# A change to a kernel

A Trainium2 kernel in raw Bass. Each change is traced through the code before it is run; then its result is given, and at the end why.

## The inputs

From the reference program:

~~~python
D_MODEL = 1024
BATCH = 1
SEQ = 1024
DEPTH = 2
DEC_BATCH = 8
DEC_SEQ = 1
PAST_LEN = 2048
PAGE_SIZE = 128
HEAD_DIM = 64
CONV_WIDTH = 256
CONV_K = 3
MLA_HEADS = 8
Q_RANK = 256
KV_RANK = 128
QK_NOPE = 64
QK_ROPE = 32
V_DIM = 64
ROPE_THETA = 10000.0
Q_BLOCK = 128
MLSTM_HEADS = 4
MLSTM_DH = 64
MLSTM_WIDTH = MLSTM_HEADS * MLSTM_DH
MLSTM_CHUNK = 64
MIX_WIDTH = CONV_WIDTH + MLA_HEADS * V_DIM + MLSTM_WIDTH
N_MIX_HEADS = MIX_WIDTH // HEAD_DIM
N_IN = 3 * CONV_WIDTH + Q_RANK + KV_RANK + QK_ROPE + 4 * MLSTM_WIDTH + 2 * MLSTM_HEADS
N_GROUPS = 4
EXPERTS_PER_GROUP = 8
N_EXPERTS = N_GROUPS * EXPERTS_PER_GROUP
TOP_K = 2
D_EXPERT = 256
MOE_BLOCK = 128
D_PLE = 256
DN_ALPHA = (2 * DEPTH) ** 0.25
DN_BETA = (8 * DEPTH) ** -0.25
LN_EPS = 1e-5
RMS_EPS = 1e-6
kernel_name = "hymba_conv_mla_mlstm_hmoe_step"
~~~

The reference program's inputs, by name, type and shape:

~~~text
x_prompt: float32 [1, 1024, 1024]
x_sample: float32 [8, 1, 1024]
cache_ckv: float32 [2, 160, 128, 128]
cache_krope: float32 [2, 160, 128, 32]
state_conv: float32 [2, 8, 2, 256]
state_mlstm_C: float32 [2, 8, 4, 64, 64]
state_mlstm_n: float32 [2, 8, 4, 64]
state_mlstm_m: float32 [2, 8, 4]
page_table: int32 [8, 16]
p_prompt: float32 [2, 1, 1024, 256]
p_sample: float32 [2, 8, 1, 256]
ln0_g: float32 [1024]
ln0_b: float32 [1024]
w_in: float32 [2, 1024, 2216]
conv_w: float32 [2, 3, 256]
q_norm_g: float32 [2, 256]
w_uq: float32 [2, 256, 768]
kv_norm_g: float32 [2, 128]
w_ukv: float32 [2, 128, 1024]
mlstm_gate_b: float32 [2, 8]
mix_norm_g: float32 [2, 1024]
w_out: float32 [2, 1024, 1024]
ln1_g: float32 [2, 1024]
ln1_b: float32 [2, 1024]
w_group: float32 [2, 1024, 4]
b_group: float32 [2, 4]
w_expert: float32 [2, 1024, 32]
b_expert: float32 [2, 32]
e_gate: float32 [2, 32, 1024, 256]
e_up: float32 [2, 32, 1024, 256]
e_down: float32 [2, 32, 256, 1024]
w_pe: float32 [2, 256, 1024]
w_pg: float32 [2, 1024, 1024]
ln2_g: float32 [2, 1024]
ln2_b: float32 [2, 1024]
~~~

## The kernel

This version passes the check below. Parts that the changes do not touch are left out, as marked.

~~~python
from contextlib import ExitStack, nullcontext
import concourse.bass as bass
from concourse import mybir
F32 = mybir.dt.float32
I32 = mybir.dt.int32
ALU = mybir.AluOpType
ACT = mybir.ActivationFunctionType
AX = mybir.AxisListType
ds = bass.ds
P = 128
D = 1024
KC = D // P
SEQ, DECB, PAST = 1024, 8, 2048
DEPTH = 2
TP = SEQ // P
NT = TP + 1
# ... lines 17 to 19 left out
CONVW, QR, KVR, ROPE, NOPE, VD = 256, 256, 128, 32, 64, 64
H, QK = 8, 96
HALF = ROPE // 2
NH, DH, MW = 4, 64, 256
# ... lines 24 to 28 left out
NE, NG, EPG, DE = 32, 4, 8, 256
DPLE = 256
ALPHA = (2 * DEPTH) ** 0.25
LN_EPS, RMS_EPS = 1e-5, 1e-6
SCALE = float(QK) ** -0.5
PAGES, PAGE = PAST // P, P
NEG = -1e30
# ... lines 36 to 42 stand in the diff
XROWS = REST + 2 * (SEQ + DECB) + P
# ... lines 44 to 51 left out
        self.eng, self.sem, self.base, self.steps, self.n = eng, sem, turn * steps, steps, 0
    def did(self, ins):
        self.n += 1
        ins.then_inc(self.sem, 1)
# ... lines 56 to 59 left out
class Phase:
# ... lines 61 to 70 left out
    def sb(self, name, shape, dt=F32):
        return self.ctx.enter_context(self.nc.sbuf_tensor(self.fresh(name), shape, dt))
    def ps(self, name, shape, dt=F32):
        return self.ctx.enter_context(self.nc.psum_tensor(self.fresh(name), shape, dt))
    def sem(self, name):
        s = self.ctx.enter_context(self.nc.semaphore(self.fresh(name)))
        self.sems.append(s.num)
        return s
# ... lines 79 to 90 left out
def rows(t, n=P):
    return ds(t * P, n)
def of_layer(ap, layer):
    inner = "abcd"[:len(ap.shape) - 1]
    return ap[ds(layer, 1)].rearrange(f"l {' '.join(inner)} -> (l {inner[0]}) {' '.join(inner[1:])}")
# ... lines 96 to 110 left out
        self.nc, self.ph = ph.nc, ph
# ... lines 112 to 127 left out
    def load(self, eng, d, layer, first, count, phase, sem=None):
# ... lines 129 to 136 left out
SROWS, SGROUPS = 32, 4
# ... lines 138 to 161 left out
    w_tok, row = d["sb_weight"], d["sb_row"]
# ... lines 163 to 166 left out
        xT = ph.sb("pj_xT", [P, 2, KC, P])
# ... lines 168 to 189 left out
        sq = ph.sb("mp_sq", [P, QR])
# ... lines 191 to 211 left out
        ones = ph.sb("ml_ones", [NH, P])
# ... lines 213 to 221 left out
        kind = lambda k: rows4[ROWS_OF[k]:ROWS_OF[k] + NH, :]
        ib = ph.sb("ml_ib", [NH, P])
        cols = ph.sb("ml_cols", [P, 4 * NH + 2])
# ... lines 225 to 255 left out
        e_out, d_out, s_done, s_out, u_done, st_out, intra_done, inter_done, inter_out, intra_out = (
            ph.sem(n) for n in ("e_out", "d_out", "s_done", "s_out", "u_done", "st_out", "intra_done", "inter_done", "inter_out", "intra_out"))
# ... lines 258 to 397 left out
                def rows_turned(t):
                    u = t - 2
                    pe.wait_ge(o_ready, t + 1)
                    if u >= 0:
                        pe.wait_ge(q_out, 2 * u + 2)
                        pe.wait_ge(k_out, 2 * u + 2)
                    elif t:
                        pe.wait_ge(xT_ready, 2 * t)
                    for c in range(KC):
                        last = pe.transpose(f[4 + c // 4][:, (c % 4) * P:(c % 4 + 1) * P], o[:, t % 2, c::KC], ident[:, :])
                        if c % 4 == 3:
                            last.then_inc(turned, 1)
# ... lines 410 to 935 left out
    order = {n: i for i, n in enumerate(n for n in range(len(units)) if finished(n))}
# ... lines 937 to 941 left out
        probs, pT = wide[0:2], wide[2:4]
# ... lines 943 to 953 left out
        tp_done, copied = ph.sem2("tp_done"), ph.sem2("copied")
# ... lines 955 to 1183 left out
        self.C = ph.sb("ms_C", [P, VR, DH])
# ... lines 1185 to 1202 left out
WGU_B, WD_B = 2 * KC * DE * 4, 2 * D * 4
SLOT_B = WGU_B + WD_B
ROW_B = D * 4
R_HT = 0
R_WPG = R_HT + NT * ROW_B
R_WPE = R_WPG + KC * ROW_B
R_PT = R_WPE + 2 * ROW_B
R_PP = R_PT + 2048
R_SIG = R_PP + 2048
R_WR = R_SIG + 2 * ROW_B
R_LOW = R_WR + KC * (4 + 32) * 4
R_B1 = R_LOW
R_SQ = R_B1 + ROW_B
R_WOUT = R_SQ + ROW_B
# ... lines 1217 to 1219 left out
R_END = R_G1 + ROW_B
FIXED_TOP = 229344
SCOLS = D // SGROUPS
# ... lines 1223 to 1227 left out
        place = Place(nc, FIXED_TOP - R_END)
        self.place = place
# ... lines 1230 to 1281 left out
    place = {r: n for n, r in enumerate(SA_ROUNDS)}
    with Phase(nc) as ph:
        S = ph.sb("sa_S", [P, 2, SK])
# ... lines 1285 to 1289 left out
        pT = ph.sb("sa_pT", [P, NCH, P])
# ... lines 1291 to 1295 left out
        on = ph.sb("sa_on", [P, 2, KVR])
# ... lines 1297 to 1306 left out
        prep, q_ready, tp_done, out_dve, out_act = (ph.sem(n) for n in ("prep", "q_ready", "tp_done", "out_dve", "out_act"))
# ... lines 1308 to 1545 left out
class Place:
    def __init__(self, nc, base):
# ... lines 1548 to 1555 stand in the diff
    return (sum(TURNS[:e + 1]) - 1) * UNIT // P
def experts_of(q):
    units = [e for e in range(NE) for _ in range(TURNS[e])]
# ... lines 1559 to 1565 left out
def mix_route_experts(nc, d, layer, ident, step, out):
    w_tok, dx = d["sb_weight"], d["sb_row"]
    wout, mixg, y, g1, y_loaded = out.wout, out.mixg, out.y, out.g1, out.y_loaded
    place = out.place
    with Phase(nc) as ph:
        h1 = ph.sb("h1", [P, NT, D])
# ... lines 1572 to 1586 left out
        before = ph.sb("ro_before", [P, P])
        ones = ph.sb("ro_ones", [P, P])
        part = ph.sb("ro_part", [P, 1])
# ... lines 1590 to 1600 left out
        OS = ph.sb("ro_OS", [P, NT, NE])
# ... lines 1602 to 1611 left out
        key = ph.sb("ro_key", [P, NE])
        cap = ph.sb("ro_cap", [P, NE])
        late = ph.sb("ro_late", [P, NE])
        order = ph.sb("ro_order", [P, NE])
# ... lines 1616 to 1618 left out
        tx = ph.sb("ro_tx", [P, NE])
        ty = ph.sb("ro_ty", [P, NE])
# ... lines 1621 to 1631 left out
        hT = place.at("op_hT", R_HT, [P, NT, KC, P])
        wpg = place.at("op_wpg", R_WPG, [P, KC, D])
        wpe = place.at("op_wpe", R_WPE, [P, 2, D])
        pT = place.at("op_pT", R_PT, [P, 2, 2, P])
        pp = place.at("op_p", R_PP, [P, 2, DPLE])
        sig = place.at("op_sig", R_SIG, [P, 2, D])
        wr = place.at("op_wr", R_WR, [P, KC, NR])
        b1 = place.at("op_b1", R_B1, [P, D])
        sq = place.at("op_sq", R_SQ, [P, D])
        among = place.at("ro_among", R_SQ, [P, NE, NE])
# ... lines 1642 to 1658 stand in the diff
        typ, tph = (four(0), four(1)), (four(4), four(5))
        op, lp, lb = (bank[2], bank[3]), bank[6], bank[7]
# ... lines 1661 to 1668 stand in the diff
        y_ready, ty_done, ty_dve, ty_act, o_done = (ph.sem(n) for n in ("y_ready", "ty_done", "ty_dve", "ty_act", "o_done"))
        x_ready, var_ready, xd_done, h1_ready = (ph.sem(n) for n in ("x_ready", "var_ready", "xd_done", "h1_ready"))
        th_done, th_dve, th_act, l_done, fold_steps, lT_ready, lb_done, l_ready = (
            ph.sem(n) for n in ("th_done", "th_dve", "th_act", "l_done", "fold_steps", "lT_ready", "lb_done", "l_ready"))
        pt_done, pT_ready, g_done, e_done = (ph.sem(n) for n in ("pt_done", "pT_ready", "g_done", "e_done"))
        sig_done, mul_done, base_ready = (ph.sem(n) for n in ("sig_done", "mul_done", "base_ready"))
        r_steps, r_act, r_pe, r_ready = (ph.sem(n) for n in ("r_steps", "r_act", "r_pe", "r_ready"))
# ... lines 1676 to 1681 stand in the diff
        y_all_done, tp_done, xT_dve, gu_done = (ph.sem(n) for n in ("y_all_done", "tp_done", "xT_dve", "gu_done"))
        sil_done, h_ready, ht_done, hT_ready, y_done = (ph.sem(n) for n in ("sil_done", "h_ready", "ht_done", "hT_ready", "y_done"))
        y_dve, rest_ended, last_rows = ph.sem("y_dve"), ph.sem("rest_ended"), d["sw"]["last_rows"]
        rest_free, rest_in, rest_tp, rest_xT, rest_gu, rest_sil, rest_h = (
            ph.sem(n) for n in ("rest_free", "rest_in", "rest_tp", "rest_xT", "rest_gu", "rest_sil", "rest_h"))
        rest_ht, rest_hT, rest_y, rest_out, rest_stored = (ph.sem(n) for n in ("rest_ht", "rest_hT", "rest_y", "rest_out", "rest_stored"))
# ... lines 1688 to 1692 left out
        RS = QUADS % 2
        with nc.Block() as block:
            @block.sync
            def _(sp):
# ... lines 1697 to 1705 left out
                for t in range(NT - 2):
# ... lines 1707 to 1713 left out
                    if t == SAMPLE_PARTS:
                        sp.wait_ge(s_ready, 1)
                        sp.dma_start(d["Y"][SEQ:SEQ + DECB, CONVW + H * VD:].rearrange("b (q n) -> b q n", n=VR), ysm[:, :]).then_inc(s_out, 16)
                        sp.dma_start(of_layer(d["C_s"], layer).rearrange("r (g m) -> (r g) m", g=VG), step.C[:, :, :].rearrange("p v n -> p (v n)")).then_inc(s_out, 16)
                        sp.dma_start(of_layer(d["n_s"], layer), n1[0:P:VG, :]).then_inc(s_out, 16)
                        sp.dma_start(of_layer(d["m_s"], layer).rearrange("(r o) -> r o", o=1), msc[0:P:VG, 10:11]).then_inc(s_out, 16)
                    if t == 2:
                        for buf, src in ((wpe[:, :, :].rearrange("p k n -> p (k n)"), of_layer(d["w_pe"], layer).rearrange("(p k) n -> p (k n)", k=2)),
                                         (idx[:, :], d["c_idx"]), (valid[:, :], d["c_valid"]), (before[:, :], d["c_before"]), (part[:, :], d["c_part"])):
# ... lines 1723 to 1737 stand in the diff
                sp.wait_ge(turn_ready, 1)
# ... lines 1739 to 1743 left out
                sp.wait_ge(r_ready, 2)
                sp.dma_start(tab[:, :].rearrange("o (b n) -> o b n", n=4), tabp[:, :]).then_inc(tab_loaded, 16)
                sp.wait_ge(scattered, SCATTERS * (layer + 1))
# ... lines 1747 to 1772 stand in the diff
                sp.wait_ge(y_all_done, QUADS)
                for b in rest_turns(sp, used):
# ... lines 1775 to 1781 stand in the diff
                    sp.dma_start(wd[0][:, :].rearrange("p k n -> p (k n)"),
                                 d["e_down"][ds(layer, 1), ds(e, 1)].rearrange("l e (p k) n -> (l e p) (k n)", k=2)).then_inc(rest_in, 16)
# ... lines 1784 to 1792 left out
            def _(pe):
# ... lines 1794 to 1802 left out
                def sample_product(out, xT, w, chunks):
                    for c in range(chunks):
                        for part, cols in sample_parts():
                            last = pe.matmul(out[part, 0:SCOLS], xT[:, c, 0:SROWS], w[:, c, cols],
                                             start=(c == 0), stop=(c == chunks - 1), skip_group_check=True)
                    return last
# ... lines 1809 to 1845 left out
                def logits_turned(t):
                    pe.wait_ge(lT_ready, t + 1)
                    if t:
                        pe.wait_ge(l_ready, t)
# ... lines 1850 to 1870 stand in the diff
                    if n == 0 and chunks[0] == 0:
# ... lines 1872 to 1874 left out
                    for c in chunks:
                        last = pe.matmul(gpair[0][n][:, :], hT[:, 0, c, :], wpg[:, c, n * 512:(n + 1) * 512], start=(c == 0), stop=(c == KC - 1),
# ... lines 1877 to 1909 stand in the diff
# ... lines 1910 to 1929 left out
# ... lines 1930 to 1972 stand in the diff
                def down(q):
                    if q:
                        pe.wait_ge(y_dve, 2 * q)
# ... lines 1976 to 1982 stand in the diff
                                last = pe.matmul(yp[n][part, :], heT[:, q % 2, c, part], wd[s][:, c, n * 512:(n + 1) * 512], start=(c == 0), stop=(c == 1),
# ... lines 1984 to 1986 left out
# ... lines 1987 to 1997 stand in the diff
                used = pe.value_load(tab[0:1, TOTAL:TOTAL + 1], min_val=0, max_val=BLOCKS)
# ... lines 1999 to 2009 stand in the diff
                        last = pe.transpose(htp[0][:, c, :], he[:, 0, c::2], ident[:, :])
# ... lines 2011 to 2019 left out
            def _(act):
# ... lines 2021 to 2043 left out
                def y_copied(t):
                    act.wait_ge(ty_done, 2 * t + 2)
                    act.activation(hT[:, t, 4:8, :], typ[1], ACT.Copy).then_inc(ty_act, 1)
                def h_copied(t):
                    act.wait_ge(th_done, 2 * t + 2)
                    act.activation(hT[:, t, 4:8, :], (tph if t < TP - 1 else typ)[1], ACT.Copy).then_inc(th_act, 1)
# ... lines 2050 to 2057 stand in the diff
                for t in range(NT):
# ... lines 2059 to 2068 left out
                        y_copied(t + 2)
# ... lines 2070 to 2112 stand in the diff
                used = act.value_load(tab[0:1, TOTAL:TOTAL + 1], min_val=0, max_val=BLOCKS)
                for b in rest_turns(act, used):
                    row = act.value_load(tab[0:1, ds(4 * b + 1, 1)], min_val=0, max_val=XROWS - P)
# ... lines 2116 to 2124 stand in the diff
            @block.vector
            def _(dve):
                TT, TS = dve.tensor_tensor, dve.tensor_scalar
                st = Steps(dve, steps, 0, 0)
                def sample_step():
                    C, v, o = step.C, step.v, step.o
                    z = Steps(dve, s_steps, 0, 34)
                    c, col = msc, lambda i: msc[:, i:i + 1]
                    def do(ins):
                        z.did(ins)
                        z.wait()
# ... lines 2136 to 2273 left out
                def do(ins):
                    q.did(ins)
                    q.wait()
# ... lines 2277 to 2315 left out
                dve.sem_inc(r_ready, 1)
                dve.wait_ge(r_act, 2)
                do(TS(m1[:, :], f1[:, :], 1.0, None, ALU.add))
# ... lines 2319 to 2347 stand in the diff
                q.did(dve.memset(pre[:, 0, :], 0.0))
# ... lines 2349 to 2351 left out
                q.wait()
# ... lines 2353 to 2362 stand in the diff
                do(TT(key[:, :], key[:, :], idx[:, :], ALU.mult))
# ... lines 2364 to 2372 stand in the diff
                do(TS(cnti[:, :], cnt[:, :], float(P - 1), None, ALU.add))
                do(TS(cnti[:, :], cnti[:, :], 7, None, ALU.arith_shift_right))
# ... lines 2375 to 2398 left out
                do(TS(tabf[:, 1:2], tabf[:, 1:2], float(REST), float(XROWS - P), ALU.add, ALU.min))
                do(dve.tensor_copy(tabf[:, 2:3], bincl[:, NE - 1:NE]))
# ... lines 2401 to 2420 stand in the diff
                        rows_out(q - 1)
                    dve.wait_ge(ht_done, q + 1)
                    dve.tensor_copy(heT[:, q % 2, :, :], htp[q % 2]).then_inc(hT_ready, 1)
                rows_out(QUADS - 1)
                for s in range(2):
                    dve.wait_ge(stored[s], 16 * len(range(s, QUADS - 1, 2)))
                dve.wait_ge(tab_loaded, 16)
                used = dve.value_load(tab[0:1, TOTAL:TOTAL + 1], min_val=0, max_val=BLOCKS)
# ... lines 2429 to 2435 stand in the diff
                    dve.wait_ge(rest_ht, b + 1)
                    dve.tensor_copy(heT[:, 0, :, :], htp[0]).then_inc(rest_hT, 1)
# ... lines 2438 to 2444 stand in the diff
    with Phase(nc) as ph:
        g = ph.sb("fi_g", [P, D])
# ... lines 2447 to 2461 left out
        stored = [ph.sem(f"stored{i}") for i in range(4)]
# ... lines 2463 to 2550 left out
def decoder_trunk(nc, d):
# ... lines 2552 to 2556 left out
    with ExitStack() as ctx:
        ident = ctx.enter_context(nc.sbuf_tensor("ident", [P, P], F32))
        d["sb_weight"] = ctx.enter_context(nc.sbuf_tensor("route_weight", [P, 2, NT], F32))
        d["sb_row"] = ctx.enter_context(nc.sbuf_tensor("route_row", [P, 2, NT], mybir.dt.uint32))
# ... lines 2561 to 2569 left out
        for layer in range(LAYERS):
# ... lines 2571 to 2616 left out
    pp, ps = np.asarray(inputs["p_prompt"])[:, 0], np.asarray(inputs["p_sample"])[:, :, 0]
# ... lines 2618 to 2641 left out
~~~

## The check

Each version is built for the chip and then run in the instruction-level simulator with its race detector on. The run must end, and the outputs must be finite and agree with the reference within bounds. A version can fail by a data race, a semaphore race, a deadlock, NaN or inf, wrong values, a read of memory that it has not written, or a refusal by the build. The simulator fills memory that was never written with NaN and refuses most reads of bytes that still belong to an earlier tile. The race detector takes semaphore waits and drains, with what follows from them, as order. Queue order serves between TensorE's matmuls and transposes, except in the row-tile case below; on another engine it does not order a compute instruction's write after an earlier compute instruction's read, whatever the distance. It also counts as data races, when nothing orders them, two engines on one PSUM bank and 32-partition quadrant, reads included; two matmuls from different row tiles of one tiling mode into one bank and quadrant; and two Pool instructions in which different Q7 cores both read or both write the same 16 partitions, the cores being counted from each operand's start partition. A wait on an engine's compute instruction covers its earlier compute instructions. Most reads of SBUF or PSUM bytes last written under another tensor's name are refused, padding included.

## Change 1, to the kernel above

~~~diff
--- before.py
+++ after.py
@@ -36,7 +36,7 @@
 UNIT, CAP = 32, 64
 TRIPLES = 19
 TWOS = NE - TRIPLES
-TURNS = [4] + [3] * (TRIPLES - 1) + [2] * TWOS
+TURNS = [2] * TWOS + [3] * (TRIPLES - 1) + [4]
 QUADS = sum(TURNS) * UNIT // P
 REST = sum(TURNS) * UNIT
 BLOCKS = 2 * (SEQ + DECB) // (CAP + 1) + 1
@@ -1548,8 +1548,17 @@
         self.nc, self.base = nc, base
     def at(self, name, offset, shape, dt=F32):
         return self.nc.alloc_sbuf_tensor_at(name, shape, dt, offset=self.base + offset)
-SLOTS = 5
-XSLOTS = 4
+SLOTS, FIRST_SLOTS, FIRST_TURNS = 5, 3, 15
+XSLOTS = 3
+EARLY, DEFERRED = (0, 1, 2, 3, TP, 4), (5, 6, 7)
+HALVES = 2 * len(DEFERRED)
+P_ORDER = ((0, 0), (1, 0), (2, 0), (3, 0), (0, 1), (4, 0), (1, 1), (5, 0), (2, 1))
+def slot_of(e):
+    return e % FIRST_SLOTS if e < FIRST_TURNS else (FIRST_SLOTS + e - FIRST_TURNS) % SLOTS
+def uses_of(e):
+    return sum(slot_of(x) == slot_of(e) for x in range(e + 1))
+def before_in_slot(e):
+    return max((x for x in range(e) if slot_of(x) == slot_of(e)), default=None)
 def first_quad(e):
     return sum(TURNS[:e]) * UNIT // P
 def last_quad(e):
@@ -1642,17 +1651,18 @@
         G = place.at("ms_G", R_PT, [P, G_ALL])
         CQ = place.at("ms_CQ", R_SIG, [P, VR, DH])
         VK = place.at("ms_VK", R_SIG + ROW_B, [P, VR, DH])
-        slot_at = (R_WOUT, R_WOUT + SLOT_B, R_HT, R_WPG + 2048, R_WOUT - SLOT_B)
-        wgu = [place.at(f"ex_wgu{s}", o, [P, 2, KC, DE]) for s, o in enumerate(slot_at)]
-        wd = [place.at(f"ex_wd{s}", o + WGU_B, [P, 2, D]) for s, o in enumerate(slot_at)]
-        xe = h1[:, 0:XSLOTS, :]
-        xT = place.at("ex_xT", R_HT + SLOT_B, [P, 2, KC, P])
-        sil = place.at("ex_sil", R_HT + SLOT_B + 2 * ROW_B, [P, 2, DE])
-        he = place.at("ex_h", R_HT + SLOT_B + 2 * ROW_B + 2048, [P, 2, DE])
-        heT = place.at("ex_hT", R_WPG, [P, 2, 2, P])
-        ye = place.at("ex_y", R_WPG + 2048 + SLOT_B, [P, 2, D])
-        assert slot_at[1] + SLOT_B <= R_END
-        assert R_HT + SLOT_B + 2 * ROW_B + 4096 <= R_WPG and R_WPG + 2048 + SLOT_B + 2 * ROW_B <= slot_at[4]
+        gu_at = (R_WOUT, R_WOUT + SLOT_B, R_HT, R_WPG, R_WPG + WGU_B)
+        wd_at = (R_WOUT + WGU_B, R_WOUT + SLOT_B + WGU_B, R_B1, R_WPE, R_SIG)
+        wgu = [place.at(f"ex_wgu{s}", o, [P, 2, KC, DE]) for s, o in enumerate(gu_at)]
+        wd = [place.at(f"ex_wd{s}", o, [P, 2, D]) for s, o in enumerate(wd_at)]
+        xe = [h1[:, i, :] for i in range(XSLOTS)]
+        xT = [h1[:, 3 + i, :].rearrange("p (c n) -> p c n", c=KC) for i in range(2)]
+        ye = [h1[:, TP, :], hT[:, 4].rearrange("p c n -> p (c n)")]
+        sil = place.at("ex_sil", R_HT + 8 * ROW_B, [P, 2, DE])
+        he = place.at("ex_h", R_HT + 8 * ROW_B + 2048, [P, 2, DE])
+        heT = place.at("ex_hT", R_PT, [P, 2, 2, P])
+        pTd = step.C[:, 0:3 * 2 * P // DH, :].rearrange("p v n -> p (v n)").rearrange("p (j c n) -> p j c n", j=3, c=2)
+        assert wd_at[1] + WD_B <= R_END and WGU_B == 4 * ROW_B and R_B1 + WD_B == R_WOUT
         bank = [ph.ps(f"op_bank{i}", [P, 512]) for i in range(8)]
         four = lambda i: bank[i][:, :].rearrange("p (c n) -> p c n", c=4)
         pair = lambda i: bank[i][:, :].rearrange("p (c n) -> p c n", c=2)
@@ -1661,8 +1671,9 @@
         gpair = ((bank[4], bank[5]), (bank[0], bank[1]))
         ptp = bank[7][:, 0:2 * P].rearrange("p (c n) -> p c n", c=2)
         msp = bank[7]
-        tpe, gu, htp, yp = (four(0), four(1)), (pair(2), pair(3)), (bank[4], bank[5]), (bank[6], bank[7])
-        htp = [b[:, 0:2 * P].rearrange("p (c n) -> p c n", c=2) for b in htp]
+        tpe, gu, yp = (four(0), four(1)), (pair(2), pair(3)), (bank[6], bank[7])
+        htp = [pair(4)[:, i, :].rearrange("p (c n) -> p c n", c=2) for i in range(2)]
+        dbank = bank[5]
         c_loaded, r_loaded, wpg_loaded, p_loaded = ph.sem("c_loaded"), ph.sem("r_loaded"), ph.sem("wpg_loaded"), ph.sem2("p_loaded")
         x_loaded, base_stored = ph.sem2("x_loaded"), ph.sem2("base_stored")
         steps, sq_done, ms_ready, sd_done = (ph.sem(n) for n in ("steps", "sq_done", "ms_ready", "sd_done"))
@@ -1676,6 +1687,7 @@
         s_steps, s_acts, s_rep, s_ready, s_out = (ph.sem(n) for n in ("s_steps", "s_acts", "s_rep", "s_ready", "s_out"))
         tab_loaded, dx_ready = ph.sem("tab_loaded"), ph.sem("dx_ready")
         turn_ready, turn_loaded = ph.sem("turn_ready"), ph.sem("turn_loaded")
+        late_gate, late_sig, late_emb, late_mul = (ph.sem(n) for n in ("late_gate", "late_sig", "late_emb", "late_mul"))
         x_in = [ph.sem(f"x_in{i}") for i in range(XSLOTS)]
         gu_in, wd_in = ([ph.sem(f"{n}{i}") for i in range(SLOTS)] for n in ("gu_in", "wd_in"))
         stored = ph.sem2("stored")
@@ -1723,15 +1735,15 @@
                             sp.dma_start(buf, src).then_inc(r_loaded, 16)
                         out.load_weights(sp, d, layer, wpg, "w_pg", wpg_loaded)
                 def load_rows(q):
-                    sp.dma_start(xe[:, q % XSLOTS, :], d["XR"][rows(q)]).then_inc(x_in[q % XSLOTS], 16)
+                    sp.dma_start(xe[q % XSLOTS], d["XR"][rows(q)]).then_inc(x_in[q % XSLOTS], 16)
                 def load_gate_up(e):
-                    s = e % SLOTS
+                    s = slot_of(e)
                     expert = sp.value_load(turn[0:1, e:e + 1], min_val=0, max_val=NE - 1)
                     for n, w in enumerate(("e_gate", "e_up")):
                         sp.dma_start(wgu[s][:, n].rearrange("p k n -> p (k n)"),
                                      d[w][ds(layer, 1), ds(expert, 1)].rearrange("l e (p k) n -> (l e p) (k n)", k=KC)).then_inc(gu_in[s], 16)
                 def load_down(e):
-                    s = e % SLOTS
+                    s = slot_of(e)
                     expert = sp.value_load(turn[0:1, e:e + 1], min_val=0, max_val=NE - 1)
                     sp.dma_start(wd[s][:, :].rearrange("p k n -> p (k n)"),
                                  d["e_down"][ds(layer, 1), ds(expert, 1)].rearrange("l e (p k) n -> (l e p) (k n)", k=2)).then_inc(wd_in[s], 16)
@@ -1747,26 +1759,30 @@
                 for q in range(XSLOTS):
                     sp.wait_ge(base_ready, q + 1)
                     load_rows(q)
-                sp.wait_ge(g_done, 2 * 6)
+                sp.wait_ge(g_done, 2 * 4)
                 load_gate_up(2)
+                sp.wait_ge(base_ready, EARLY.index(TP) + 1)
                 load_down(2)
-                sp.wait_ge(e_done, NT)
-                load_gate_up(3)
-                load_down(3)
-                for s in range(2):
-                    sp.wait_ge(base_stored[s], 16 * (NT // 2 + 1 - s))
-                load_gate_up(4)
-                load_down(4)
-                todo = [(last_quad(e - SLOTS) + 0.5, 0, load_gate_up, e) for e in range(SLOTS, NE)]
-                todo += [(last_quad(e - SLOTS) + 1.5, 1, load_down, e) for e in range(SLOTS, NE)]
+                todo = []
+                for e in range(FIRST_SLOTS, NE):
+                    was = before_in_slot(e)
+                    todo.append((last_quad(was) + 0.5 if was is not None else HALVES - 0.2, 0, load_gate_up, e))
+                    todo.append((last_quad(was) + 1.5 if was is not None else HALVES + 0.8, 1, load_down, e))
                 todo += [(q - XSLOTS - 0.5, 2, load_rows, q) for q in range(XSLOTS, QUADS)]
                 for _, kind, load, n in sorted(todo, key=lambda a: a[0:2]):
-                    if kind == 0:
-                        sp.wait_ge(gu_done, last_quad(n - SLOTS) + 1)
-                    elif kind == 1:
-                        sp.wait_ge(y_all_done, last_quad(n - SLOTS) + 1)
+                    was = before_in_slot(n) if kind < 2 else None
+                    if kind == 2:
+                        sp.wait_ge(tp_done, 2 * (n - XSLOTS) + 2)
+                    elif was is None and kind == 0:
+                        sp.wait_ge(late_gate, HALVES)
+                    elif was is None:
+                        sp.wait_ge(late_emb, HALVES)
+                        for s in range(2):
+                            sp.wait_ge(base_stored[s], 16 * len(range(s, NT, 2)))
+                    elif kind == 0:
+                        sp.wait_ge(gu_done, last_quad(was) + 1)
                     else:
-                        sp.wait_ge(tp_done, 2 * (n - XSLOTS) + 2)
+                        sp.wait_ge(y_all_done, last_quad(was) + 1)
                     load(n)
                 sp.wait_ge(tab_loaded, 16)
                 used = sp.value_load(tab[0:1, TOTAL:TOTAL + 1], min_val=0, max_val=BLOCKS)
@@ -1775,7 +1791,7 @@
                     e = sp.value_load(tab[0:1, ds(4 * b, 1)], min_val=0, max_val=NE - 1)
                     row = sp.value_load(tab[0:1, ds(4 * b + 1, 1)], min_val=0, max_val=XROWS - P)
                     sp.wait_ge(rest_free, b + 1)
-                    sp.dma_start(xe[:, 0, :], d["XR"][ds(row, P)]).then_inc(rest_in, 16)
+                    sp.dma_start(xe[0], d["XR"][ds(row, P)]).then_inc(rest_in, 16)
                     for n, w in enumerate(("e_gate", "e_up")):
                         sp.dma_start(wgu[0][:, n].rearrange("p k n -> p (k n)"),
                                      d[w][ds(layer, 1), ds(e, 1)].rearrange("l e (p k) n -> (l e p) (k n)", k=KC)).then_inc(rest_in, 16)
@@ -1850,21 +1866,21 @@
                     else:
                         pe.wait_ge(fold_steps, 4)
                     pe.matmul(lb[:, 0:NR], lT[:, :], fold[:, :], start=True, stop=True).then_inc(lb_done, 1)
-                def p_turned(t):
-                    pe.wait_ge(p_loaded[t % 2], 16 * (t // 2 + 1))
-                    if t:
-                        pe.wait_ge(pT_ready, t)
+                def p_turned(k):
+                    pe.wait_ge(p_loaded[k % 2], 16 * (k // 2 + 1))
+                    if k:
+                        pe.wait_ge(pT_ready, k)
                     for c in range(2):
-                        last = pe.transpose(ptp[:, c, :], pp[:, t % 2, c::2], ident[:, :])
+                        last = pe.transpose(ptp[:, c, :], pp[:, k % 2, c::2], ident[:, :])
                     last.then_inc(pt_done, 1)
                 def rows_turned(q):
                     pe.wait_ge(x_in[q % XSLOTS], 16 * (q // XSLOTS + 1))
                     if q:
                         pe.wait_ge(xT_dve, 2 * q)
                     else:
-                        pe.wait_ge(sig_done, 2 * TP)
+                        pe.wait_ge(sig_done, 2 * len(EARLY))
                     for c in range(KC):
-                        last = pe.transpose(tpe[c // 4][:, c % 4, :], xe[:, q % XSLOTS, c::KC], ident[:, :])
+                        last = pe.transpose(tpe[c // 4][:, c % 4, :], xe[q % XSLOTS][:, c::KC], ident[:, :])
                         if c % 4 == 3:
                             last.then_inc(tp_done, 1)
                 def first_gate(n, chunks):
@@ -1877,33 +1893,48 @@
                                          skip_group_check=True)
                     if chunks[-1] == KC - 1:
                         last.then_inc(g_done, 1)
-                def gates(t):
-                    if t == 1:
+                def gates(i, n):
+                    t = EARLY[i]
+                    if i == 1:
                         pe.wait_ge(th_dve, NT)
                         pe.wait_ge(th_act, NT)
-                    if t >= 2:
-                        pe.wait_ge(sig_done, 2 * (t - 1))
-                    if t == TP:
-                        sample_product(gpair[t % 2][0], hT[:, t], wpg, KC).then_inc(g_done, 2)
-                        return
-                    for n in range(2):
-                        for c in range(KC):
-                            last = pe.matmul(gpair[t % 2][n][:, :], hT[:, t, c, :], wpg[:, c, n * 512:(n + 1) * 512], start=(c == 0), stop=(c == KC - 1))
-                        last.then_inc(g_done, 1)
-                def embeddings(t):
-                    pe.wait_ge(pT_ready, t + 1)
-                    if t:
-                        pe.wait_ge(mul_done, t)
+                    if i >= 2:
+                        pe.wait_ge(sig_done, 2 * (i - 1))
+                    for c in range(KC):
+                        last = pe.matmul(gpair[i % 2][n][:, :], hT[:, t, c, :], wpg[:, c, n * 512:(n + 1) * 512], start=(c == 0), stop=(c == KC - 1))
+                    last.then_inc(g_done, 1)
+                def embeddings(i):
+                    t = EARLY[i]
+                    pe.wait_ge(pT_ready, P_ORDER.index((i, 0)) + 1)
+                    if i:
+                        pe.wait_ge(mul_done, i)
                     else:
                         pe.wait_ge(x_ready, 2 * NT)
                         pe.wait_ge(r_loaded, CONSTS)
                     if t == TP:
-                        sample_product(op[1], pT[:, t % 2], wpe, 2).then_inc(e_done, 1)
+                        sample_product(op[1], pT[:, i % 2], wpe, 2).then_inc(e_done, 1)
                         return
                     for n in range(2):
                         for c in range(2):
-                            last = pe.matmul(op[n][:, :], pT[:, t % 2, c, :], wpe[:, c, n * 512:(n + 1) * 512], start=(c == 0), stop=(c == 1))
+                            last = pe.matmul(op[n][:, :], pT[:, i % 2, c, :], wpe[:, c, n * 512:(n + 1) * 512], start=(c == 0), stop=(c == 1))
                     last.then_inc(e_done, 1)
+                def deferred_gate(h):
+                    j, n = divmod(h, 2)
+                    if h:
+                        pe.wait_ge(late_mul, h)
+                    else:
+                        pe.wait_ge(sig_done, 2 * len(EARLY) - 2)
+                    for c in range(KC):
+                        last = pe.matmul(dbank[:, :], hT[:, DEFERRED[j], c, :], wpg[:, c, n * 512:(n + 1) * 512], start=(c == 0), stop=(c == KC - 1))
+                    last.then_inc(late_gate, 1)
+                def deferred_embedding(h):
+                    j, n = divmod(h, 2)
+                    pe.wait_ge(late_sig, h + 1)
+                    if h == 0:
+                        pe.wait_ge(pT_ready, NT)
+                    for c in range(2):
+                        last = pe.matmul(dbank[:, :], pTd[:, j, c, :], wpe[:, c, n * 512:(n + 1) * 512], start=(c == 0), stop=(c == 1))
+                    last.then_inc(late_emb, 1)
                 pe.wait_ge(step.loaded, 192)
                 pe.matmul(msp[:, 0:G_ALL], step.rep[:, :], step.g[:, :], start=True, stop=True).then_inc(s_rep, 1)
                 y_turned(0)
@@ -1930,43 +1961,50 @@
                 logits(NT - 1)
                 first_gate(1, range(KC // 2, KC))
                 logits_turned(NT - 1)
-                for t in range(NT):
-                    if t == TP:
-                        rows_turned(0)
-                    if t:
-                        gates(t)
+                pe.wait_ge(l_ready, NT)
+                p_turned(0)
+                p_turned(1)
+                embeddings(0)
+                gates(1, 0)
+                pe.wait_ge(r_ready, 1)
+                pe.wait_ge(pT_ready, 2)
+                pe.matmul(bank[6][:, 0:NT * NE], ones[:, :], OS[:, :, :].rearrange("p t e -> p (t e)"), start=True, stop=True)
+                pe.matmul(bank[7][:, 0:NT * NE], before[:, :], OS[:, :, :].rearrange("p t e -> p (t e)"), start=True, stop=True).then_inc(r_pe, 1)
+                gates(1, 1)
+                embeddings(1)
+                for i in range(2, len(EARLY)):
+                    if EARLY[i] < TP:
+                        gates(i, 0)
+                    if i == 2:
+                        pe.wait_ge(r_ready, 2)
+                    p_turned(P_ORDER.index((i, 0)))
+                    if EARLY[i] < TP:
+                        gates(i, 1)
                     else:
-                        pe.wait_ge(l_ready, NT)
-                        p_turned(0)
-                    if t == 1:
-                        pe.wait_ge(r_ready, 2)
-                    if t + 1 < NT:
-                        p_turned(t + 1)
-                    embeddings(t)
-                    if t == 0:
-                        pe.wait_ge(r_ready, 1)
-                        pe.wait_ge(pT_ready, 2)
-                        pe.matmul(bank[6][:, 0:NT * NE], ones[:, :], OS[:, :, :].rearrange("p t e -> p (t e)"), start=True, stop=True)
-                        pe.matmul(bank[7][:, 0:NT * NE], before[:, :], OS[:, :, :].rearrange("p t e -> p (t e)"), start=True, stop=True).then_inc(r_pe, 1)
+                        pe.wait_ge(sig_done, 2 * (i - 1))
+                        sample_product(gpair[i % 2][0], hT[:, TP], wpg, KC).then_inc(g_done, 2)
+                    if i >= 3:
+                        p_turned(P_ORDER.index((i - 3, 1)))
+                    embeddings(i)
+                rows_turned(0)
+                deferred_gate(0)
                 def units(q):
                     for j, e in enumerate(experts_of(q)):
-                        yield slice(j * UNIT, (j + 1) * UNIT), e % SLOTS
+                        yield slice(j * UNIT, (j + 1) * UNIT), slot_of(e)
                 def gate_up(q):
                     pe.wait_ge(xT_dve, 2 * q + 2)
                     if q < 2:
-                        pe.wait_ge(mul_done, TP + q)
+                        pe.wait_ge(mul_done, len(EARLY))
                     for e in range(NE):
                         if first_quad(e) == q:
-                            pe.wait_ge(gu_in[e % SLOTS], 32 * (e // SLOTS + 1))
+                            pe.wait_ge(gu_in[slot_of(e)], 32 * uses_of(e))
                     for c in range(KC):
                         for part, s in units(q):
-                            last = pe.matmul(gu[q % 2][part], xT[:, q % 2, c, part], wgu[s][:, :, c, :], start=(c == 0), stop=(c == KC - 1),
+                            last = pe.matmul(gu[q % 2][part], xT[q % 2][:, c, part], wgu[s][:, :, c, :], start=(c == 0), stop=(c == KC - 1),
                                              skip_group_check=True)
                     last.then_inc(gu_done, 1)
                 def hidden_turned(q):
                     pe.wait_ge(h_ready, q + 1)
-                    if q == 0:
-                        pe.wait_ge(sig_done, 2 * NT)
                     for c in range(2):
                         last = pe.transpose(htp[q % 2][:, c, :], he[:, q % 2, c::2], ident[:, :])
                     last.then_inc(ht_done, 1)
@@ -1976,7 +2014,7 @@
                     pe.wait_ge(hT_ready, q + 1)
                     for e in range(NE):
                         if first_quad(e) == q:
-                            pe.wait_ge(wd_in[e % SLOTS], 16 * (e // SLOTS + 1))
+                            pe.wait_ge(wd_in[slot_of(e)], 16 * uses_of(e))
                     for n in range(2):
                         for c in range(2):
                             for part, s in units(q):
@@ -1987,11 +2025,15 @@
                     last.then_inc(y_all_done, 1)
                 for q in range(QUADS):
                     gate_up(q)
+                    if q < HALVES:
+                        deferred_embedding(q)
                     if q + 1 < QUADS:
                         rows_turned(q + 1)
                     if q:
                         down(q - 1)
                     hidden_turned(q)
+                    if q + 1 < HALVES:
+                        deferred_gate(q + 1)
                 down(QUADS - 1)
                 pe.sem_inc(rest_free, 1)
                 pe.wait_ge(tab_loaded, 16)
@@ -1999,11 +2041,11 @@
                 for b in rest_turns(pe, used):
                     pe.wait_ge(rest_in, 64 * (b + 1))
                     for c in range(KC):
-                        last = pe.transpose(tpe[c // 4][:, c % 4, :], xe[:, 0, c::KC], ident[:, :])
+                        last = pe.transpose(tpe[c // 4][:, c % 4, :], xe[0][:, c::KC], ident[:, :])
                     last.then_inc(rest_tp, 1)
                     pe.wait_ge(rest_xT, b + 1)
                     for c in range(KC):
-                        last = pe.matmul(gu[0], xT[:, 0, c, :], wgu[0][:, :, c, :], start=(c == 0), stop=(c == KC - 1))
+                        last = pe.matmul(gu[0], xT[0][:, c, :], wgu[0][:, :, c, :], start=(c == 0), stop=(c == KC - 1))
                     last.then_inc(rest_gu, 1)
                     pe.wait_ge(rest_h, b + 1)
                     for c in range(2):
@@ -2050,8 +2092,9 @@
                 def root(t):
                     act.wait_ge(var_ready, t + 1)
                     act.activation(dx1[:, :], vx[:, :], ACT.Sqrt).then_inc(xd_done, 1)
-                def load_p(t):
-                    act.dma_start(pp[:, t % 2, :], of_layer(d["p_all"], layer)[rows(t)]).then_inc(p_loaded[t % 2], 16)
+                def load_p(k):
+                    i, late = P_ORDER[k]
+                    act.dma_start(pp[:, k % 2, :], of_layer(d["p_all"], layer)[rows((DEFERRED if late else EARLY)[i])]).then_inc(p_loaded[k % 2], 16)
                 y_copied(0)
                 head_squares(1)
                 y_copied(1)
@@ -2070,43 +2113,65 @@
                     if 1 <= t < SAMPLE_PARTS:
                         sample_step(t)
                 h_copied(NT - 1)
-                def p_copied(t):
-                    act.wait_ge(pt_done, t + 1)
-                    if t + 2 < NT:
-                        load_p(t + 2)
-                    if t >= 2:
-                        act.wait_ge(e_done, t - 1)
-                    act.activation(pT[:, t % 2], ptp, ACT.Copy).then_inc(pT_ready, 1)
+                def p_copied(k):
+                    i, late = P_ORDER[k]
+                    act.wait_ge(pt_done, k + 1)
+                    if k + 2 < NT:
+                        load_p(k + 2)
+                    if late:
+                        act.wait_ge(s_out, 64)
+                    elif i >= 2:
+                        act.wait_ge(e_done, i - 1)
+                    act.activation(pTd[:, i] if late else pT[:, i % 2], ptp, ACT.Copy).then_inc(pT_ready, 1)
                 act.wait_ge(r_steps, 2)
                 act.activation(ge[:, :, :], gd[:, :, :], ACT.Exp).then_inc(r_act, 1)
                 p_copied(0)
+                p_copied(1)
                 act.wait_ge(r_steps, 26)
                 act.activation(f1[:, :], m1[:, :], ACT.Exp).then_inc(r_act, 1)
-                def stored_base(t):
-                    act.wait_ge(base_ready, t + 1)
-                    act.dma_start(d["BASE"][rows(t)], sig[:, t % 2, :]).then_inc(base_stored[t % 2], 16)
-                for t in range(NT):
-                    if t >= 2:
-                        act.wait_ge(base_stored[t % 2], 16 * (t // 2))
-                    if t == TP:
-                        act.wait_ge(g_done, 2 * t + 2)
-                        act.activation(sig[:, t % 2, 0:SCOLS], gpair[t % 2][0][:, 0:SCOLS], ACT.Sigmoid).then_inc(sig_done, 2)
-                    for n in range(2 if t < TP else 0):
-                        act.wait_ge(g_done, 2 * t + n + 1)
-                        act.activation(sig[:, t % 2, n * 512:(n + 1) * 512], gpair[t % 2][n][:, :], ACT.Sigmoid).then_inc(sig_done, 1)
-                    if t + 1 < NT:
-                        p_copied(t + 1)
-                    if t:
-                        stored_base(t - 1)
-                stored_base(NT - 1)
+                def stored_base(i):
+                    act.wait_ge(base_ready, i + 1)
+                    act.dma_start(d["BASE"][rows((EARLY + DEFERRED)[i])], sig[:, i % 2, :]).then_inc(base_stored[i % 2], 16)
+                def sigmoid(i, n):
+                    act.wait_ge(g_done, 2 * i + n + 1)
+                    act.activation(sig[:, i % 2, n * 512:(n + 1) * 512], gpair[i % 2][n][:, :], ACT.Sigmoid).then_inc(sig_done, 1)
+                for i, t in enumerate(EARLY):
+                    if i >= 2:
+                        act.wait_ge(base_stored[i % 2], 16 * (i // 2))
+                    if t < TP:
+                        sigmoid(i, 0)
+                    if i >= 2:
+                        p_copied(P_ORDER.index((i, 0)))
+                    if t < TP:
+                        sigmoid(i, 1)
+                    else:
+                        act.wait_ge(g_done, 2 * i + 2)
+                        act.activation(sig[:, i % 2, 0:SCOLS], gpair[i % 2][0][:, 0:SCOLS], ACT.Sigmoid).then_inc(sig_done, 2)
+                    if i >= 3:
+                        p_copied(P_ORDER.index((i - 3, 1)))
+                    if i:
+                        stored_base(i - 1)
+                def deferred_sigmoid(h):
+                    j, n = divmod(h, 2)
+                    i = len(EARLY) + j
+                    if n == 0:
+                        if j == 0:
+                            stored_base(i - 1)
+                        act.wait_ge(base_stored[i % 2], 16 * (i // 2))
+                    act.wait_ge(late_gate, h + 1)
+                    act.activation(sig[:, i % 2, n * 512:(n + 1) * 512], dbank[:, :], ACT.Sigmoid).then_inc(late_sig, 1)
                 def stored_rows(q):
                     act.wait_ge(y_dve, 2 * q + 2)
-                    act.dma_start(d["YR"][rows(q)], ye[:, q % 2, :]).then_inc(stored[q % 2] if q < QUADS - 1 else last_rows, 16)
+                    act.dma_start(d["YR"][rows(q)], ye[q % 2]).then_inc(stored[q % 2] if q < QUADS - 1 else last_rows, 16)
                 for q in range(QUADS):
+                    if q < HALVES:
+                        deferred_sigmoid(q)
                     act.wait_ge(gu_done, q + 1)
                     act.activation(sil[:, q % 2, :], gu[q % 2][:, 0, :], ACT.Silu).then_inc(sil_done, 1)
                     if q:
                         stored_rows(q - 1)
+                    if q in range(2, HALVES + 1, 2):
+                        stored_base(len(EARLY) + q // 2 - 1)
                 stored_rows(QUADS - 1)
                 act.sem_inc(rest_stored, 16)
                 act.wait_ge(tab_loaded, 16)
@@ -2116,9 +2181,9 @@
                     act.wait_ge(rest_gu, b + 1)
                     act.activation(sil[:, 0, :], gu[0][:, 0, :], ACT.Silu).then_inc(rest_sil, 1)
                     act.wait_ge(rest_out, b + 1)
-                    act.dma_start(d["YR"][ds(row, P)], ye[:, RS, :]).then_inc(rest_stored, 16)
+                    act.dma_start(d["YR"][ds(row, P)], ye[RS]).then_inc(rest_stored, 16)
                 for s in range(2):
-                    act.wait_ge(base_stored[s], 16 * (NT // 2 + 1 - s))
+                    act.wait_ge(base_stored[s], 16 * len(range(s, NT, 2)))
                     act.wait_ge(stored[s], 16 * len(range(s, QUADS - 1, 2)))
                 act.wait_ge(rest_stored, 16 * used + 16)
                 act.sem_inc(rest_ended, 1)
@@ -2319,29 +2384,39 @@
                 do(dve.reciprocal(m1[:, :], m1[:, :]))
                 do(TT(w_tok[:, 0, :], m1[:, :], gw[:, :], ALU.mult))
                 do(TT(w_tok[:, 1, :], w_tok[:, 0, :], f1[:, :], ALU.mult))
-                def gate(t):
-                    dve.wait_ge(e_done, t + 1)
+                def gate(i):
+                    t = EARLY[i]
+                    dve.wait_ge(e_done, i + 1)
                     if t == TP:
-                        dve.wait_ge(sig_done, 2 * t + 2)
+                        dve.wait_ge(sig_done, 2 * i + 2)
                         for part, cols in sample_parts():
-                            st.did(TT(sq[0:SROWS, cols], op[1][part, 0:SCOLS], sig[part, t % 2, 0:SCOLS], ALU.mult))
+                            st.did(TT(sq[0:SROWS, cols], op[1][part, 0:SCOLS], sig[part, i % 2, 0:SCOLS], ALU.mult))
                         st.wait()
                         dve.sem_inc(mul_done, 1)
-                        st.did(TS(sig[:, t % 2, :], h1[:, t, :], ALPHA, None, ALU.mult))
+                        st.did(TS(sig[:, i % 2, :], h1[:, t, :], ALPHA, None, ALU.mult))
                         st.wait()
-                        TT(sig[0:SROWS, t % 2, :], sig[0:SROWS, t % 2, :], sq[0:SROWS, :], ALU.add).then_inc(base_ready, 1)
+                        TT(sig[0:SROWS, i % 2, :], sig[0:SROWS, i % 2, :], sq[0:SROWS, :], ALU.add).then_inc(base_ready, 1)
                         return
                     for n in range(2):
-                        half = sig[:, t % 2, n * 512:(n + 1) * 512]
-                        dve.wait_ge(sig_done, 2 * t + n + 1)
+                        half = sig[:, i % 2, n * 512:(n + 1) * 512]
+                        dve.wait_ge(sig_done, 2 * i + n + 1)
                         st.did(TT(half, op[n][:, :], half, ALU.mult))
                     st.wait()
                     dve.sem_inc(mul_done, 1)
-                    dve.scalar_tensor_tensor(sig[:, t % 2, :], h1[:, t, :], ALPHA, sig[:, t % 2, :], ALU.mult, ALU.add).then_inc(base_ready, 1)
+                    dve.scalar_tensor_tensor(sig[:, i % 2, :], h1[:, t, :], ALPHA, sig[:, i % 2, :], ALU.mult, ALU.add).then_inc(base_ready, 1)
+                def deferred(h):
+                    j, n = divmod(h, 2)
+                    i = len(EARLY) + j
+                    half = sig[:, i % 2, n * 512:(n + 1) * 512]
+                    dve.wait_ge(late_emb, h + 1)
+                    TT(half, dbank[:, :], half, ALU.mult).then_inc(late_mul, 1)
+                    if n == 1:
+                        dve.wait_ge(late_mul, h + 1)
+                        dve.scalar_tensor_tensor(sig[:, i % 2, :], h1[:, DEFERRED[j], :], ALPHA, sig[:, i % 2, :], ALU.mult, ALU.add).then_inc(base_ready, 1)
                 def rows_turned(q):
                     for n in range(2):
                         dve.wait_ge(tp_done, 2 * q + n + 1)
-                        dve.tensor_copy(xT[:, q % 2, 4 * n:4 * n + 4, :], tpe[n]).then_inc(xT_dve, 1)
+                        dve.tensor_copy(xT[q % 2][:, 4 * n:4 * n + 4, :], tpe[n]).then_inc(xT_dve, 1)
                 gate(0)
                 tot, bef = bank[6], bank[7]
                 dve.wait_ge(r_pe, 1)
@@ -2353,10 +2428,10 @@
                 do(TT(cnt[:, :], tot[:, (NT - 1) * NE:NT * NE], pre[:, NT - 1, :], ALU.add))
                 do(TT(rank[:, :, :].rearrange("p t e -> p (t e)"), bef[:, 0:NT * NE], pre[:, :, :].rearrange("p t e -> p (t e)"), ALU.add))
                 do(dve.scalar_tensor_tensor(key[:, :], cnt[:, :], float(2 * NE), idx[:, :], ALU.mult, ALU.subtract))
-                do(TT(among[:, :, :], key[:, :].unsqueeze(1).broadcast_to([P, NE, NE]), key[:, :].unsqueeze(2).broadcast_to([P, NE, NE]), ALU.is_gt))
+                do(TT(among[:, :, :], key[:, :].unsqueeze(1).broadcast_to([P, NE, NE]), key[:, :].unsqueeze(2).broadcast_to([P, NE, NE]), ALU.is_lt))
                 do(dve.tensor_reduce(order[:, :], among[:, :, :], AX.X, ALU.add))
-                do(TS(tx[:, :], order[:, :], float(TRIPLES), None, ALU.is_lt))
-                do(TS(ty[:, :], order[:, :], 1.0, None, ALU.is_lt))
+                do(TS(tx[:, :], order[:, :], float(TWOS), None, ALU.is_ge))
+                do(TS(ty[:, :], order[:, :], float(NE - 1), None, ALU.is_ge))
                 do(TT(key[:, :], tx[:, :], ty[:, :], ALU.add))
                 do(TS(cap[:, :], key[:, :], float(UNIT), float(CAP), ALU.mult, ALU.add))
                 do(TS(key[:, :], order[:, :], part[:, 0:1], None, ALU.is_equal))
@@ -2364,9 +2439,8 @@
                 do(dve.tensor_reduce(turnf[:, :], key[:, :], AX.X, ALU.add))
                 do(dve.tensor_copy(turnp[:, :], turnf[:, :]))
                 dve.sem_inc(turn_ready, 1)
-                do(TS(late[:, :], order[:, :], 1.0, float(TRIPLES + 1), ALU.add, ALU.min))
+                do(TS(late[:, :], order[:, :], float(TWOS), 0.0, ALU.subtract, ALU.max))
                 do(dve.scalar_tensor_tensor(tx[:, :], order[:, :], 2.0, late[:, :], ALU.mult, ALU.add))
-                do(TT(tx[:, :], tx[:, :], ty[:, :], ALU.subtract))
                 do(TS(tx[:, :], tx[:, :], float(UNIT), None, ALU.mult))
                 do(TT(cnt[:, :], cnt[:, :], cap[:, :], ALU.subtract))
                 do(TS(cnt[:, :], cnt[:, :], 0.0, None, ALU.max))
@@ -2401,20 +2475,21 @@
                 do(dve.memset(tabf[:, 3:4], 0.0))
                 do(dve.tensor_copy(tabp[:, :], tabf[:, :]))
                 dve.sem_inc(r_ready, 1)
-                for t in range(1, TP):
-                    gate(t)
+                for i in range(1, len(EARLY)):
+                    gate(i)
                 rows_turned(0)
-                gate(TP)
                 def rows_out(q):
                     if q >= 2:
                         dve.wait_ge(stored[q % 2], 16 * (q // 2))
                     dve.wait_ge(y_done, q + 1)
-                    dve.tensor_copy(ye[:, q % 2, 0:512], yp[0][:, :]).then_inc(y_dve, 1)
+                    dve.tensor_copy(ye[q % 2][:, 0:512], yp[0][:, :]).then_inc(y_dve, 1)
                     dve.wait_ge(y_all_done, q + 1)
-                    dve.tensor_copy(ye[:, q % 2, 512:], yp[1][:, :]).then_inc(y_dve, 1)
+                    dve.tensor_copy(ye[q % 2][:, 512:], yp[1][:, :]).then_inc(y_dve, 1)
                 for q in range(QUADS):
                     dve.wait_ge(sil_done, q + 1)
                     TT(he[:, q % 2, :], sil[:, q % 2, :], gu[q % 2][:, 1, :], ALU.mult).then_inc(h_ready, 1)
+                    if q < HALVES:
+                        deferred(q)
                     if q + 1 < QUADS:
                         rows_turned(q + 1)
                     if q:
@@ -2429,7 +2504,7 @@
                 for b in rest_turns(dve, used):
                     dve.wait_ge(rest_tp, b + 1)
                     for n in range(2):
-                        last = dve.tensor_copy(xT[:, 0, 4 * n:4 * n + 4, :], tpe[n])
+                        last = dve.tensor_copy(xT[0][:, 4 * n:4 * n + 4, :], tpe[n])
                     last.then_inc(rest_xT, 1)
                     dve.wait_ge(rest_sil, b + 1)
                     TT(he[:, 0, :], sil[:, 0, :], gu[0][:, 1, :], ALU.mult).then_inc(rest_h, 1)
@@ -2438,7 +2513,7 @@
                     dve.wait_ge(rest_y, b + 1)
                     dve.wait_ge(rest_stored, 16 * b + 16)
                     for n in range(2):
-                        last = dve.tensor_copy(ye[:, RS, n * 512:(n + 1) * 512], yp[n][:, :])
+                        last = dve.tensor_copy(ye[RS][:, n * 512:(n + 1) * 512], yp[n][:, :])
                     last.then_inc(rest_out, 1)
 def combine_last(nc, d, layer, ident):
     w_tok, row = d["sb_weight"], d["sb_row"]
~~~

### Trace

1. Hunks in order.
- TURNS is reversed to `[2]*13 + [3]*18 + [4]`.
- FIRST_SLOTS, FIRST_TURNS, EARLY, DEFERRED, P_ORDER and `slot_of` are added, and XSLOTS goes from 4 to 3.
- `wgu`, `wd`, `xe`, `xT`, `ye`, `sil`, `he`, `heT` and `pTd` are placed anew. Both `htp` halves go to bank 4, and bank 5 becomes `dbank`.
- Four `late_*` semaphores are added.
- SP gets new load order and waits.
- PE: `gates` and `embeddings` are indexed by i, `p_turned` by its position k in P_ORDER, and deferred halves run inside the expert loop.
- ACT: `load_p`, `p_copied`, `sigmoid`, `stored_base` and `deferred_sigmoid`.
- DVE: `gate(i)`, `deferred(h)`, ascending rank, one removed subtract.

2. Routing arithmetic. The sum is 26+54+4 = 84, so QUADS = 21 as before. With `is_lt`, `order` counts smaller keys, so it ascends. `tx` is order ≥ 13 and `ty` is order ≥ 31, giving caps 64, 96 and 128, which match TURNS. The start is 2·order + max(order−13, 0). Order 13 gives 26; order 31 gives 62+18 = 80, and sum(TURNS[:31]) is 80. The removed subtract belonged to the old front-loaded 4. ACT's `r_steps` waits of 2 and 26 come before it. Values agree.

3. Slots. e0..e14 use e%3; e15→3, e16→4, e17→0 (was 12), e18→1 (was 13), e19→2 (was 14), e20→3 (was 15). Quads: q0 = e0,e1; q1 = e2,e3; q6 = e12,e13; q7 = e13,e14; q8 = e15,e16; q9 = e16,e17. No quad holds two experts in one slot. `uses_of(17)` is 6 (0,3,6,9,12,17), matching six loads of 32.

4. Can SP block the loads it must issue? Sorted start: rows 3 (`tp_done` 2), gates e3,e4 (`gu_done` 1), rows 4, gates e5,e6 (`gu_done` 2), downs e3,e4 (`y_all_done` 1), rows 5. `gate_up(1)` needs only e2,e3 gates. `down(0)` follows `gate_up(1)` and `rows_turned(2)`, whose rows are among the first three. At key 5.8, e15/e16 gates need `late_gate` 6, which comes from `deferred_gate(5)` in PE iteration 4. At 6.8 the downs need `late_emb` 6 (iteration 5) and all nine base stores. The last store is ACT's `stored_base(8)` at q=6, after `gu_done` 7 and `stored_rows(5)`; e12, e13 and rows 7 are loaded at earlier keys. `down(8)` comes later. No cycle.

5. Overlays of weights. WGU_B is 16384 bytes, four 4096-byte rows. `wgu[2]` covers hT 0..3; `g_done` 8 means gates i=0..3, i.e. t=0..3, are complete, and covers earlier PE reads. `wd[2]` covers b1 and sq; `base_ready` 5 is `gate(4)`, whose last add reads sq. Does anything printed use sq later? `among` is in the routing before `gate(1)`, and `gate(5)` and `deferred` do not touch it. `wgu[3]`,`wgu[4]` cover exactly wpg after `late_gate` 6. `wd[3]`,`wd[4]` cover wpe and sig after `late_emb` 6 and base_stored 80/64. These close.

6. hT remnants. `ye[1]` is hT[4], last read by gates i=5; the first write, `rows_out(1)`, follows `y_done` 2. `sil` and `he` (2048 bytes each) fill hT[8], read by the i=4 sample product before `gu_done` 1. Deferred hT 5..7 remain intact. `heT` covers pT; its write follows `ht_done` 1, after `embeddings(5)`.

7. h1 reuse, where DVE queue order does not help. `xe[q]` loads wait `base_ready` q+1, which is the gate of t=q, and follow `scattered`. `xT[0]` is h1[3]: `gate(3)` reads it, and the `st.wait()` of gates 4 and 5 waits on later DVE instructions, covering that read. `xT[1]` is h1[4], read by the last instruction of `gate(5)`, which increments `base_ready` to 6 with no `st.wait()` after. Does DVE's `rows_turned(1)` race with it? `deferred_sigmoid(0)` calls `stored_base(5)`, waiting `base_ready` 6; its sigmoid raises `late_sig` 1; PE's `deferred_embedding(0)` waits for that and raises `late_emb` 1; DVE's `deferred(0)` waits `late_emb` 1 before `rows_turned(1)`. Ordered. `ye[0]`, h1[TP], was read by `gate(4)`'s scaled copy, which is `st.wait()`ed.

8. p order. PE issues p_turned 0,1 then 2; 3,4; 5,6; 7,8, matching P_ORDER indices. ACT copies in the same sequence. Early i≥2 waits `e_done` i−1, freeing pT[i%2]. Late copies k=4,6,8 go to `pTd`: 12·64 = 768 = 3·2·128 elements of `step.C`; CQ's one-row space of 4096 bytes bounds VR by 16, and the routine's rows make 12 fit if VR is 16 (its definition is left out). The ACT wait `s_out` 64 equals the four SP stores, C's among them. Whether another printed reader of C follows: none. PE reads `pTd` after `pT_ready` 9.

9. PE and ACT interplay for i=2..5. `gates(2,0)` needs `sig_done` 2; `p_turned(2)` needs `r_ready` 2, so bank 7's counts are read. `p_turned(4)` waits pT_ready 4, ACT's copy after `sigmoid(3,0)`, whose `g_done` 7 PE has already issued. i=4: `sig_done` 6 frees bank 4. i=5: `sig_done` 8 frees banks 0,1, and ACT's base_stored[1] 32 is stores 1 and 3, already issued. Sig buffers: i=6 waits base_stored[0] 48 (0,2,4), i=7 waits [1] 48 (1,3,5), i=8 waits [0] 64 (through 6, issued at q=2). Each precedes its wait on ACT.

10. PSUM. The Trainium skill's PSUM page treats two engines on one bank and quadrant as a collision even at disjoint columns. With both `htp` halves in bank 4, can `hidden_turned(q+1)` meet DVE's copy of half q? `down(q)` is issued between and waits `hT_ready` q+1, the copy's own increment. It closes. First use of bank 4: `sig_done` 12 in `rows_turned(0)` covers the sample sigmoid.
Bank 5: `deferred_gate(0)` waits `sig_done` 10, after sigmoid(2,1); then gate→`late_gate`→ACT→`late_sig`→embedding→`late_emb`→DVE→`late_mul`→next gate. Each turn is ordered. Bank 7: `yp` follows pT_ready 9 in `deferred_embedding(0)`. Banks 2,3: `gate_up` waits `mul_done` 6. tpe banks 0,1: `sig_done` 12.

11. Deferred loop trips. h=0: PE gate_up(0), embedding(0) waits late_sig 1; ACT gives that before waiting gu_done 1. DVE: he(0), deferred(0), rows_turned(1), then heT. PE: rows_turned(1), hidden_turned(0), deferred_gate(1) with late_mul 1. No inversion. h=5: deferred(5) raises base_ready to 9. `stored_base` at q=2,4,6 takes i=6,7,8, waiting 7,8,9. DRAM rows come from `(EARLY + DEFERRED)[i]`, so every tile lands at its own t. In `deferred`, the n=1 addition waits late_mul h+1 for both halves.

12. Remaining expert loop. xe slots: `tp_done` 2(q−3)+2 against three buffers, x_in 16·(q//3+1). xT[q%2] rewrite follows sil_done of quad q−1, hence gate_up(q−2). The rest loop uses xe[0], xT[0], ye[1] (RS = 1), htp[0], with waits unchanged. Added semaphores are three net.

13. Forecast. The riskiest new access is `xT[1]` over h1[4], closed by `act.wait_ge(base_ready, i + 1)` feeding `late_sig` and `late_emb`. The shared `htp` bank is closed by `hT_ready` in `down`. Unseen lines (VR, Pool code, first expert loads) carry the remaining doubt. No printed line leads to a fault, so a pass is expected.

Verdict before the run: it passes the check (chance of passing: 84 in 100).

### Result

The version failed with a data race.

~~~text
RaceCondition: Single-core race (core 0)
WRITE(first_v_2) without proper synchronization with prior op READ(h1) that updates sw_last_rows to 16, but this WRITE only waited on sw_last_rows >= 0. Both are SDMA packets (numbered per (queue, engine) ring, over the whole run, in the order their producers registered them): prior is packets on HWDGE queue of Activation (qActDynamicHW) engines 0,1,2,3,4,5,6,7,8,9,10,11,12,13,14,15 (#42 on engine 0); current is packets on HWDGE queue of SP (qSPDynamicHW) engines 0,1,2,3,4,5,6,7,8,9,10,11,12,13,14,15 (#514 on engine 0): different DMA queues, and nothing but a waited semaphore orders packets ac [cut]
Prior Instruction I-13304 : ACT DMACopy wait:S[y_dve]>=42 out=[dt.float32@scratch_YR_set+2621440:[[1024, 128], [1, 1024]]] in=[dt.float32@h1_set+8192:[[9216, 128], [1, 1024]]] queue=qActDynamicHW mode=Copy oob_is_err=True cce_op=AluOpType.bypass single_packet=False ant_dge_precooked=True  update:S[sw_last_rows]+=16
Current Instruction I-14732 :  SP DMACopy out=[dt.float32@first_v_2_set:[[1024, 128], [1, 1024]]] in=[dt.float32@in_ln2_g_set:[[0, 128], [1, 1024]]] queue=qSPDynamicHW mode=Copy oob_is_err=True cce_op=AluOpType.bypass single_packet=False ant_dge_precooked=True  update:S[gains_2]+=16
~~~

## Trying a fix

The prior line is ACT's last row store: it waits `y_dve` 42, which is 2 * 20 + 2, so q = 20, and reads `h1` at element 8192, which is h1[TP]. The current line is SP's gains load into `first_v_2`, a tensor of a later phase, likely over the freed bytes; the message is cut. The line `ye = [h1[:, TP, :], ...` set it off. Before, `ye` was a placed tensor outside the phase's own space, and `stored_rows` could leave q = 20 on `last_rows`, which no printed line of this block awaits. ACT's closing waits cover only q up to 19. A repair must finish that read before its bytes are reused, yet still give `last_rows` its 16. Counting it on `stored[0]` needs no guess at the running value of `last_rows` or at later phases' layout, unlike another home for `ye[0]`.

~~~diff
--- before.py
+++ after.py
@@ -2163,5 +2163,5 @@
                 def stored_rows(q):
                     act.wait_ge(y_dve, 2 * q + 2)
-                    act.dma_start(d["YR"][rows(q)], ye[q % 2]).then_inc(stored[q % 2] if q < QUADS - 1 else last_rows, 16)
+                    act.dma_start(d["YR"][rows(q)], ye[q % 2]).then_inc(stored[q % 2], 16)
                 for q in range(QUADS):
                     if q < HALVES:
@@ -2185,6 +2185,7 @@
                 for s in range(2):
                     act.wait_ge(base_stored[s], 16 * len(range(s, NT, 2)))
-                    act.wait_ge(stored[s], 16 * len(range(s, QUADS - 1, 2)))
+                    act.wait_ge(stored[s], 16 * len(range(s, QUADS, 2)))
                 act.wait_ge(rest_stored, 16 * used + 16)
+                act.sem_inc(last_rows, 16)
                 act.sem_inc(rest_ended, 1)
             @block.vector
~~~

ACT now waits `stored[0]` 176 and `stored[1]` 160 before it leaves the block, so the read of h1[TP] is over before its bytes are reused, and `last_rows` still rises by 16. DVE's wait for 160 stays safe: `rows_out(20)` waited for 160 before the store that adds the eleventh 16. The risks are an unprinted waiter that needs `last_rows` earlier and a second fault hidden behind the first, the larger doubt. Chance of passing: 81 in 100.

The patched version passed the check.

The run confirms that ending quad 20's store inside the phase removes the reported race and that no wait the run reached, printed or left out, needed `last_rows` sooner; the patched version was not run on a chip. It cures the fault. It gives up the overlap of that store with the next phase, and it holds `last_rows` back behind the rest loop and the base stores. A closing wait on `last_rows` itself would also do, but its running count is not printed.

## Why change 1 failed

The rule is that a DMA issued from ACT or SP may still read its source until a semaphore wait shows it complete, so an engine or a DMA on another queue must not write those bytes before that. The Trainium skill's DMA page names the completion semaphore as the ordering that a kernel author has between dependent DMAs. Formerly the late store's source was a `place.at` buffer in the fixed region below `FIXED_TOP`. The later phases' layout and the wait on `last_rows` are left out, so that those bytes were not reused too early is inferred from that version's pass. A chip could store gains as expert rows; not run.

The trace in hindsight. Step 12 is the miss: it lists the rest loop's "ye[1] (RS = 1)" with "waits unchanged" and never runs the last store, q = 20. Step 6 checked only the first write into `ye[1]`, and step 7 looked only at the earlier reader of h1[TP]. None of them asked whether each store ends before its source is given up.

The printed line `stored[q % 2] if q < QUADS - 1 else last_rows` answers that for the last quad, and the diff shows its source moving from `place.at("ex_y", ...)` to a tensor made by `ph.sb`. Step 13's "No printed line leads to a fault" is therefore false, and its riskiest access, `xT[1]`, was not the exposed one. The patched version adds the missing wait and leaves the placement alone.

To carry over. When a change moves a DMA's source buffer from fixed placement into a tensor that its phase frees, run the last trip and check that the store's own semaphore is waited before those bytes are reused.
